# A change to a kernel

A Trainium2 kernel in raw Bass. Each change is traced through the code before it is run; then its result is given, and at the end why.

## The inputs

From the reference program:

~~~python
D_MODEL = 2048
BATCH = 1
SEQ = 256
DEPTH = 1
HEAD_DIM = 128
ATTN_WIDTH = 3 * D_MODEL // 4
N_ATTN_HEADS = ATTN_WIDTH // HEAD_DIM
ATTN_GROUPS = ((128, 1), (512, 4), (2048, 16))
N_GROUPS = len(ATTN_GROUPS)
HEADS_PER_GROUP = N_ATTN_HEADS // N_GROUPS
ATTN_OUT_WIDTH = HEADS_PER_GROUP * HEAD_DIM
BAND = 128
ROPE_THETA = 10000.0
POOL_WIDTH = D_MODEL // 4
POOL_WINDOWS = (2, 4, 8, 16)
POOL_GROUP = POOL_WIDTH // len(POOL_WINDOWS)
IN_WIDTH = 3 * ATTN_WIDTH + POOL_WIDTH + 2 * D_MODEL
PEER_HEADS = 8
PEER_QUERY_DIM = 256
PEER_HALF = PEER_QUERY_DIM // 2
PEER_N_KEYS = 128
PEER_N_EXPERTS = PEER_N_KEYS * PEER_N_KEYS
PEER_TOPK = 16
PEER_CHUNK = 128
EPS = 1e-6
CTX_LEN = 256
GRID_W = 64
DA_HEADS = 8
DA_HALF = HEAD_DIM // 2
MLA_HEADS = 8
MLA_NOPE = 128
MLA_ROPE = 64
MLA_V = 128
Q_RANK = 384
KV_RANK = 256
ROPE_DIM = 64
ROPE_BASE = 10000.0
D_FF = 5632
CONV_W = 3
N_MOD = 6
Q_BLOCK = 128
DA_WIDTH = DA_HEADS * HEAD_DIM
MLA_WIDTH = MLA_HEADS * MLA_V
def setup_inputs(seed=0):
    out = dict(first_inputs(seed))
    for name, value in second_inputs(seed + 1).items():
        if name != "x":
            out[name + "_2"] = value
    return out
def setup_inputs(seed=0):
    import zlib
    import numpy as np
    out = dict(_drawn_inputs(seed))
    spreads = {}
    factors = {'ada_b': 3.513,
     'norm1_g': 8.0,
     'pool_scale': 3.372,
     'norm2_g': 6.858,
     'final_g': 2.877,
     'norm1_w_2': 7.817,
     'q_norm_w_2': 8.0,
     'kv_norm_w_2': 8.0,
     'w_uq_2': 3.122,
     'lambda_q1_2': 4.538,
     'lambda_q2_2': 8.0,
     'lambda_k2_2': 8.0,
     'subln_w_2': 17.28,
     'norm2_w_2': 3.768,
     'conv_b_2': 8.0}
    for name, (base, spread) in spreads.items():
        noise = np.random.default_rng([zlib.crc32(name.encode()), seed]).standard_normal(out[name].shape)
        drawn = base * np.exp(spread * noise) if base else spread * noise
        out[name] = jnp.asarray(drawn.astype(out[name].dtype))
    for name, factor in factors.items():
        out[name] = (out[name] * factor).astype(out[name].dtype)
    return out
~~~

## The kernel

This version passes the check below. Parts that the changes do not touch are left out, as marked.

~~~python
from contextlib import ExitStack
import numpy as np
import concourse.bass as bass
from concourse import mybir
ALU = mybir.AluOpType
ACT = mybir.ActivationFunctionType
AX = mybir.AxisListType.X
F32 = mybir.dt.float32
F32R = mybir.dt.float32r
U32 = mybir.dt.uint32
P = 128
T = 256
D = 2048
KC = D // P
EPS = 1e-6
# ... lines 16 to 31 left out
CTX = 256
TA = CTX + T
H2 = 8
# ... lines 35 to 38 left out
RING = 4
BANKS = 4
U = 8
PIECES = 4
APART = 64 / 1024
DEEP = 2 * PIECES
PB = 4
OHT, OHB = 4, 4
TWO = 2
# ... lines 48 to 60 stand in the diff
MIX_AFTER = 35
SPLIT, USED = {}, {}
# ... lines 63 to 69 stand in the diff
    _t += _tiles * _pieces
    _n += _tiles * _pieces - _outs
CONST = {}
_t = 0
for _name, _n in (("mask0", 3 * P), ("mask1", 3 * T), ("cos1", T), ("sin1", T), ("perm1", P),
                  ("ident", P), ("cos2", T), ("sin2", T), ("perm2", P), ("iota", P), ("rcount", 4 * T), ("ones", P)):
# ... lines 76 to 87 left out
NORMS = (("a1", KC, T, D, True), ("kv", 2, TA, 2 * P, False), ("q", 3, T, 3 * P, False))
NORM_AT = {n[0]: i for i, n in enumerate(NORMS)}
RUN = {"b1": 0, "a2": 1, "ctx": 2, "b2": 3, "f2": 4}
# ... lines 91 to 93 left out
def before(name, what):
    ahead = NORMS[:NORM_AT[name]]
    if what == "squares":
        return sum(max(1, n[1] // 4) for n in ahead)
    if what == "scaled":
        return sum(n[1] for n in ahead)
    return sum(n[1] for n in ahead if n[4])
class Chain:
    def __init__(self, eng, sem):
        self.eng, self.sem, self.n, self.turn = eng, sem, 0, None
# ... lines 104 to 106 left out
    def sync(self):
        if self.turn is None:
            self.eng.wait_ge(self.sem, self.n)
        else:
            base, i, per = self.turn
            self.eng.wait_ge(self.sem, i * per + (base + self.n))
# ... lines 113 to 116 left out
        self.turn = (self.n, i, per)
        self.n = 0
    def leave(self, turns):
        base, _, per = self.turn
        assert self.n == per, (self.n, per)
        self.n, self.turn = base + per * turns, None
def build_program(nc, A, out):
    with ExitStack() as ctx:
# ... lines 125 to 138 left out
        rs = sb("rs", [P, TA])
# ... lines 140 to 142 left out
        cb = sb("cb", [P, 2, D])
# ... lines 144 to 146 left out
        ring_low = nc.alloc_sbuf_tensor_at("ring_low", [P, RING, D], F32R, offset=nc.lookup_mloc("ring").addr)[:]
        def split_room(name, kb, *shape):
            return nc.alloc_sbuf_tensor_at(name, [P, *shape], F32R, offset=arena_at + int(kb * 1024))[:]
        ps = ctx.enter_context(nc.psum_tensor("ps", [P, 8, 512], F32))
        gates_dram = nc.dram_tensor("gates_scratch", (NG, P, NBLK, 16 * BLK), F32, kind="Internal").ap()
        def room(kb, *shape, dt=F32):
            n = int(np.prod(shape))
            at = int(kb * 256)
            assert at + n <= 105 * 256, (kb, shape)
            v = arena[:, at:at + n]
            if dt is not F32:
                v = v.bitcast(dt)
            if len(shape) == 2:
                return v.rearrange("p (a b) -> p a b", a=shape[0])
            if len(shape) == 3:
                return v.rearrange("p (a b c) -> p a b c", a=shape[0], b=shape[1])
            return v
        def cst(name):
            return const[:, CONST[name][0]:CONST[name][1]]
        def vc(name):
            return vec[:, VEC[name][0]:VEC[name][1]]
# ... lines 168 to 217 left out
        X2 = nc.alloc_sbuf_tensor_at("x2", [P, KC, TA], F32, offset=arena_at + 81 * 1024)[:]
        X2L, X2H = split_room("x2_low", 81, KC, TA), split_room("x2_high", 49, KC, TA)
        W2 = split_room("w_parts_2", 113 + APART, DEEP, PB * P)
        q2 = room(0, H2, T)
        k2 = room(8, H2, TA)
# ... lines 223 to 232 stand in the diff
        adaf = ada[:, :, :].rearrange("p a b -> p (a b)")
        prob = [adaf[:, 1024 * j:1024 * j + 1024].rearrange("p (a b) -> p a b", a=2) for j in range(3)]
        wt2 = [adaf[:, 3072 + 512 * j:3584 + 512 * j] for j in range(2)]
        rs8 = room(0, H2, T)
        sq8 = room(8, H2, T)
        ML, MH = split_room("heads_low", 16 + 2 * APART, KC, T), split_room("heads_high", 32 + 2 * APART, KC, T)
        WO2 = split_room("w_parts_out_2", APART, DEEP, PB * P)
        HH, HL = split_room("hidden_high", 32, FF, T), split_room("hidden_low", 92 + 2 * APART, FF, T)
        WF = split_room("w_parts_ff", 76 + APART, DEEP, PB * P)
        gp = [const[:, 264 * j:264 * j + T + 2] for j in range(2)]
        gc = [const[:, 528 + T * j:528 + T * (j + 1)] for j in range(2)]
        def rope_step(n):
            if n < 4:
# ... lines 246 to 256 stand in the diff
                if p == 6:
                    return None, i * (per // 4) + (OUTS["down"] + n)
                return i * (11 * per // 4) + (3 + USED["down"] + 11 * n + (p - 6 if p >= 7 else p - 5)), None
            if j == PIECES - 1:
                return None, i * per + (OUTS[stage_name] + u - 1)
            return i * (3 * per) + (USED[stage_name] + 3 * u + j - 2), None
        w_slot = [sem(f"w_slot{j}") for j in range(RING)]
        acc_full = sem("acc_full")
        acc_free = sem("acc_free")
# ... lines 266 to 280 left out
        squared = sem("squared")
        summed = sem("summed")
        var_ready = sem("var_ready")
        std_ready = sem("std_ready")
        scaled = sem("scaled")
        shifted = sem("shifted")
        rotated = sem("rotated")
        roped = sem("roped")
# ... lines 289 to 305 left out
        final_ready = sem("final_ready")
# ... lines 307 to 341 left out
        def _(sp):
            def load(slot, src, made, n=D):
                if made is not None:
                    sp.wait_ge(acc_full, made)
                sp.dma_start(ring[:, slot % RING, 0:n], src).then_inc(w_slot[slot % RING], 16)
            sp.dma_start(cb[:, 0, :], A["c"]).then_inc(c_in, 16)
            for t in range(32):
                if t >= 8:
                    sp.wait_ge(a0_used, t - 7)
                sp.dma_start(ada0[t % 8], A["ada"][t]).then_inc(a0_slot[t % 8], 16)
                if t == 8:
                    sp.dma_start(hT[:], A["x"]).then_inc(x_in, 16)
                if t == 16:
                    sp.dma_start(cst("ones"), A["const"][:, CONST["ones"][0]:]).then_inc(const_in, 16)
                    sp.dma_start(vec[:], A["vec"]).then_inc(const_in, 16)
            for u in range(RING):
                load(u, A["w_in"][u], None)
            sp.dma_start(const[:, 0:CONST["ones"][0]], A["const"][:, 0:CONST["ones"][0]]).then_inc(tables_in, 16)
            sp.dma_start(mixw, A["pool_mix"]).then_inc(tables_in, 16)
# ... lines 361 to 371 left out
            first = OUTS["peer"] + 1 - RING
            with sp.Fori(0, NG) as i:
                for u in range(32):
                    src = A["peer_down"] if u < 16 else A["peer_up"]
                    load(u, src[i * 16 + u % 16], i * 32 + (first + u))
            first = OUTS["q2"] + 1 - RING
            with sp.Fori(0, 3) as i:
                for u in range(U):
# ... lines 380 to 392 stand in the diff
                    load(u, A["w_up_2"][i * RING + u], i * RING + (first + u))
            for u in range(RING):
                load(u, A["w_down_2"][u], first + 88 + u, 11 * P)
            with sp.Fori(0, KC - 1) as i:
                for u in range(RING):
                    if u < 3:
                        sp.wait_ge(piece_used, i * 11 + (PIECES - 1 + USED["down"] + 3 * u + 3))
                    load(u, A["w_down_2"][i * 4 + (4 + u)], None if u < 3 else i + (OUTS["down"] + 1), 11 * P)
            for b in range(4):
                sp.wait_ge(final_ready, KC + 4 * (b + 1))
# ... lines 403 to 405 left out
        def _(pool_e):
            def ada_load(tile, slot, src):
                pool_e.wait_ge(a_free, tile + 1)
                pool_e.dma_start(ada[:, slot, :], src).then_inc(a_slot[slot], 16)
# ... lines 410 to 413 left out
            pool_e.wait_ge(acc_full, OUTS["wq"])
            pool_e.dma_start(keys, A["keys"]).then_inc(keys_in, 16)
# ... lines 416 to 423 left out
            pool_e.dma_start(cb[:, 0, :], A["c_2"]).then_inc(c2_in, 16)
            pool_e.dma_start(cb[:, 1, :], A["c_ctx_2"]).then_inc(c2_in, 16)
# ... lines 426 to 434 left out
            pool_e.wait_ge(acc_full, OUTS["peer"] + 32 * (NG - 1) + 16)
            pool_e.dma_start(ctxT, A["ctx"]).then_inc(ctx_in, 16)
        @block.scalar
        def _(act):
            ch = Chain(act, act_done)
            def act_fn(*a, **k):
                return nc.scalar.activation(*a, **k)
            def norm(name, src, sqd, dst, shift=None, cols=T, high_to=None, also_high=None):
                i, n = NORM_AT[name], NORMS[NORM_AT[name]][1]
                for b in range(max(1, n // 4)):
                    w = min(4, n)
                    act_fn(sqd[:, 4 * b:4 * b + w, :], src[:, 4 * b:4 * b + w, :], ACT.Square).then_inc(squared, 1)
                act.wait_ge(var_ready, i + 1)
                act_fn(rs[:, 0:cols], rs[:, 0:cols], ACT.Sqrt).then_inc(std_ready, 1)
                if shift is not None:
                    for k in range(n):
                        act.wait_ge(scaled, before(name, "scaled") + k + 1)
                        act_fn(dst[:, k, :] if high_to is None else high_to[:, k, :], dst[:, k, :], ACT.Identity,
                               bias=shift[:, k:k + 1]).then_inc(shifted, 1)
                if also_high is not None:
                    act.wait_ge(shifted, before(name, "shifted") + n)
                    for b in range(4):
                        act_fn(also_high[:, 4 * b:4 * b + 4, :], dst[:, 4 * b:4 * b + 4, :], ACT.Copy)\
                            .then_inc(xh_ready, 1)
# ... lines 459 to 465 left out
            def shift_high(name, z, x, xh, gain, shift, blocks=range(4)):
                at = KC * RUN[name]
# ... lines 468 to 474 left out
            def high(parts, stage_name, i, per, u, slot, n=PIECES * PB, pieces=PIECES, fresh=False):
# ... lines 476 to 517 left out
            for k in range(36):
# ... lines 519 to 522 left out
                else:
                    to = ga[:, k - 4, :] if k < 20 else gb[:, k - 20, :]
# ... lines 525 to 571 left out
            for n in range(16):
# ... lines 573 to 576 left out
                act.wait_ge(acc_full, o + 1)
# ... lines 578 to 581 left out
            for tb in range(2):
                act.wait_ge(cand_ready, tb + 1)
                act_fn(ids[:, 2, :].rearrange("p (h k) -> p h k", h=EH), cv, ACT.Exp).then_inc(gate_exp, 1)
                act.wait_ge(ids_turned, tb + 1)
# ... lines 586 to 598 left out
            act_fn(cb[:, 0, :], cb[:, 0, :], ACT.Silu).then_inc(c_silu, 1)
            act_fn(cb[:, 1, :], cb[:, 1, :], ACT.Silu).then_inc(c_silu, 1)
            act.wait_ge(g_stored[0], 16 + 16 * NBLK // 2)
            act.wait_ge(g_stored[1], 16 + 16 * NBLK // 2)
            def gelu(i, u):
                act.wait_ge(acc_full, i * 32 + (OUTS["peer"] + u + 1))
# ... lines 605 to 609 left out
                        tile_in("peer", i, 32, u + 1)
# ... lines 611 to 619 left out
            def squares_of(c):
                act.wait_ge(acc_free, BANKS + OUTS["peer"] + 32 * (NG - 1) + 16 + c + 1)
# ... lines 622 to 624 left out
                tile_in("peer", 0, 32, u)
# ... lines 626 to 632 left out
            act_fn(rs[:, T:2 * T], rs[:, T:2 * T], ACT.Sqrt).then_inc(root_first, 1)
            shift_high("a2", sq_h, X2[:, :, CTX:], X2H[:, :, CTX:], coef_f, mod2[:, 0:KC])
            act.wait_ge(ctx_in, 16)
            for b in range(4):
                square(sq_ctx[:, 4 * b:4 * b + 4, :], ctxT[:, 4 * b:4 * b + 4, :])
            def out_copy(o, to, n=T):
                act.wait_ge(acc_full, o + 1)
                src = ps[:, o % BANKS, 0:n]
# ... lines 641 to 646 stand in the diff
                if n + 1 < 30:
                    name, u = in2_tile(n + 1)
                    tile_in("in2", 0, 0, n + 1)
                    high(W2, name, 0, 0, u, (n + 1) % RING)
                if n == 2:
                    root("ctx")
# ... lines 653 to 658 stand in the diff
                    out_copy(OUTS[name] + u, q2[:, u, :]).then_inc(acc_free, 1)
                elif name == "k2":
                    out_copy(OUTS[name] + u, k2[:, u, :], TA).then_inc(acc_free, 1)
                elif name == "c2":
                    to = ckv[:, u, :] if u < 2 else kr if u == 2 else cq[:, u - 3, :]
                    out_copy(OUTS[name] + u, to, TA if u < 3 else T).then_inc(acc_free, 1)
                elif u % 2:
                    act.wait_ge(acc_full, OUTS[name] + u + 1)
# ... lines 667 to 680 stand in the diff
                two = u < 16
                act.wait_ge(max_ready, 8 + 1 + u + 1)
                for j in range(2 if two else 1):
                    c = 4 * (u % 3) + j
                    ins = act_fn(prob[u % 3][:, j, :], ps[:, 2 * (u % 3) + j, :], ACT.Exp,
# ... lines 686 to 693 left out
            def stage_out(u):
                head, qb = u // 2, u % 2
                act.wait_ge(o_ready, 8 + u + 1)
                cols, src = slice(qb * P, (qb + 1) * P), ps[:, 7, (u % 2) * P:(u % 2 + 1) * P]
                if u >= 16:
                    act_fn(mix[:, head, cols], src, ACT.Copy).then_inc(mix_raw, 1)
                    act_fn(MH[:, head, cols], src, ACT.Copy).then_inc(o_copied, 1)
                else:
                    act_fn(mix[:, head, cols], src, ACT.Copy).then_inc(o_copied, 1)
            stage_exp(0)
            for s in range(32 + 1):
# ... lines 705 to 710 left out
                if s in (17, 18):
                    four = slice(4 * (s - 17), 4 * (s - 17) + 4)
                    act.wait_ge(o_copied, 8 + 16)
                    act_fn(sq8[:, four, :], mix[:, four, :], ACT.Square).then_inc(sub_sq, 1)
                if s == 23:
                    act.wait_ge(sub_var, 2)
                    act_fn(rs8, rs8, ACT.Sqrt).then_inc(sub_std, 1)
# ... lines 718 to 722 left out
                    tile_in("wo2", 0, 0, 0)
                    high(WO2, "wo2", 0, 0, 0, 0)
            for n in range(1, KC + 3):
                if n < 16:
                    tile_in("wo2", 0, 0, n)
                    high(WO2, "wo2", 0, 0, n, n % RING)
                elif n < 18:
                    tile_in("up", 0, U, n - 16)
# ... lines 731 to 733 left out
                if n >= 3:
                    c = n - 3
                    act.wait_ge(acc_free, BANKS + OUTS["wo2"] + c + 1)
# ... lines 737 to 739 left out
            def gate_row(i, p):
                act.wait_ge(acc_full, i * U + (OUTS["up"] + 2 * p + 1))
# ... lines 742 to 750 left out
                        tile_in("up", i, U, u + 1)
# ... lines 752 to 759 left out
            def down_high(i, u):
                act.wait_ge(w_slot[u % RING], i * (16 * 16 // RING) + 16 * ((TILES["down"] + u) // RING + 1))
# ... lines 762 to 765 left out
            for u in range(16):
                down_high(3, u)
                if u in (2, 4, 6):
                    c = 2 * (u - 2)
                    act.wait_ge(acc_free, BANKS + OUTS["down"] + c + 4)
                    square(X[:, c:c + 4, :], hT[:, c:c + 4, :])
                if u in (9, 13):
                    c = 12 + (u - 9) // 4
                    act.wait_ge(acc_free, BANKS + OUTS["down"] + c + 1)
                    square(X[:, c, :], hT[:, c, :])
            root_table()
            for c in (14, 15):
                act.wait_ge(acc_free, BANKS + OUTS["down"] + c + 1)
                square(X[:, c, :], hT[:, c, :])
            root("f2")
        @block.tensor
        def _(pe):
            mm = nc.tensor.matmul
# ... lines 784 to 794 stand in the diff
                    ins = mm(to, ring[:, slot % RING, (at + k) * P:(at + k + 1) * P], moving(k),
                             start=(k == 0), stop=(k == n - 1))
                return ins
            def one(tile, o, emit):
                pe.wait_ge(w_slot[tile % RING], 16 * (tile // RING + 1))
# ... lines 800 to 807 left out
            def piece(to, parts, m, wait, slot, at, first, n, high, low, k_all):
                pe.wait_ge(lo_ready, wait)
                for b in range(n):
                    k = first + b
                    w_high = parts[:, m, b * P:(b + 1) * P]
                    w_low = ring_low[:, slot, (at + b) * P:(at + b + 1) * P]
                    mm(to, w_high, high(k), start=(k == 0), stop=False)
# ... lines 815 to 825 stand in the diff
                    pe.wait_ge(xl_ready, x_low + j + 1)
                    for t in range(2):
                        if j == 0:
                            bank(OUTS[name] + t)
                        ins = piece(to[t], parts, PIECES * t + j,
                                    i * (per * PIECES) + (16 + SPLIT[name] + PIECES * t + j + 1),
                                    t, PB * j, PB * j, PB, high, low, KC)
                        if j == PIECES - 1:
                            ins.then_inc(acc_full, 1)
# ... lines 835 to 843 left out
            def split_summed(name, parts, high, low, run):
                for u in range(16):
                    bank(OUTS[name] + u)
                    split_tile(name, 0, 0, u, ps[:, (OUTS[name] + u) % BANKS, 0:T], parts,
                               lambda k: high[:, k, :], lambda k: low[:, k, :])
                    if u >= 2:
# ... lines 850 to 856 stand in the diff
                        pe.wait_ge(lo_ready, i * (per * PIECES) + (16 + SPLIT[name] + PIECES * u + j + 1))
                        for tb in range(tbs):
                            to, tok = bank_of(tb), slice(tb * P, (tb + 1) * P)
                            for b in range(2):
# ... lines 861 to 867 stand in the diff
                                ins = mm(to, high[:, k, tok], w_low, start=False, stop=(k == KC - 1),
                                         skip_group_check=True)
                        ins.then_inc(piece_used if j < PIECES - 1 else acc_full, 1)
            pe.wait_ge(const_in, 32)
            norm_sum("a1", X, KC)
# ... lines 873 to 880 left out
            for m in range(HEADS // 2):
# ... lines 882 to 884 left out
                for n in (2 * m, 2 * m + 1):
                    if n >= 2:
                        pe.wait_ge(roped, n - 1)
                    mm(ps[:, 4 + n % 2, :], cst("perm1"), qk[:, 2 * n:2 * n + 2, :], start=True, stop=True)\
                        .then_inc(rotated, 1)
            def s1(u):
                hs, qb = u // 2, u % 2
                if u == 0:
                    pe.wait_ge(roped, 12)
# ... lines 894 to 923 left out
            for k in range(36):
                o = OUTS["gate"] + k + (4 if k > MIX_AFTER else 0)
                one(TILES["gate"] + k, o,
                    lambda s, b: blocks(ps[:, b, 0:T], s, KC, lambda c: X[:, c, :]).then_inc(acc_full, 1))
                if k == MIX_AFTER:
                    pe.wait_ge(pooled, 1)
                    for g in range(4):
                        o = OUTS["gate"] + MIX_AFTER + 1 + g
                        bank(o)
                        mm(ps[:, o % BANKS, 0:T], mixw[:, g, :], pads[2][:, g, PAD:], start=True, stop=True)\
                            .then_inc(acc_full, 1)
# ... lines 935 to 944 left out
            for t in range(8):
                src = attn if t % 2 == 0 else pool
                pe.wait_ge(w_slot[t % RING], 16 * ((TILES["branch"] + t) // RING + 1))
                for n in range(4):
                    o = OUTS["branch"] + 4 * t + n
                    bank(o)
                    blocks(ps[:, o % BANKS, 0:T], t, 4, lambda c: src[:, c, :], at=4 * n).then_inc(acc_full, 1)
# ... lines 952 to 974 left out
            for tb in range(2):
                pe.wait_ge(ids_ready, tb + 1)
                if tb:
                    pe.wait_ge(ids_copied, tb)
# ... lines 979 to 990 left out
            def expert_tile(i, u):
                pe.wait_ge(acc_free, i * 32 + (OUTS["peer"] + u + 1))
                xh, xl = (XH, XL) if u < 16 else (ATH, ATL)
                for j in range(PIECES):
                    if u == 16:
                        pe.wait_ge(at_ready, i * 16 + (PB * (j + 1) + TWO))
# ... lines 997 to 999 left out
                    ins.then_inc(piece_used if j < PIECES - 1 else acc_full, 1)
# ... lines 1001 to 1005 left out
                    expert_tile(i, u)
            for u in range(32):
                expert_tile(NG - 1, u)
                if u >= 18:
# ... lines 1010 to 1020 stand in the diff
                sum_squares("ctx", c, c // 4 + 1, sq_ctx, last=(c == KC - 1))
            for u in range(2, 8):
# ... lines 1023 to 1044 stand in the diff
                for n in range(8):
                    o = OUTS["ukv"] + 8 * t + n
                    bank(o)
                    if t == 0:
                        ins = blocks(ps[:, o % BANKS, :], tile, 2, lambda k: ckv[:, k, :], at=2 * n)
# ... lines 1050 to 1069 stand in the diff
                    pe.wait_ge(roped, 12 + 13)
                if u >= 3:
                    pe.wait_ge(exp_ready, 8 + u - 2)
                cols = slice(qb * P, (qb + 1) * P)
                if u < 16:
# ... lines 1075 to 1121 left out
            def up_tiles(i, first):
                for u in range(first, U):
                    pe.wait_ge(acc_free, i * U + (OUTS["up"] + 2 * (u // 2) + 2))
                    for j in range(PIECES):
# ... lines 1126 to 1128 left out
                        ins.then_inc(piece_used if j < PIECES - 1 else acc_full, 1)
# ... lines 1130 to 1133 left out
            def down_tiles(i, last=False):
                for n in range(4):
                    pe.wait_ge(acc_free, i * 4 + (OUTS["down"] + n + 1))
                    for p in range(12):
# ... lines 1138 to 1142 left out
                        ins.then_inc(piece_used if p < 11 else acc_full, 1)
# ... lines 1144 to 1153 left out
        def _(dve):
            ch = Chain(dve, dve_done)
            vv = nc.vector
            def ada_row(slot, wait, c_row, to):
                dve.wait_ge(a_slot[slot], wait)
                vv.tensor_tensor_reduce(ada[:, slot, :], ada[:, slot, :], c_row, 1.0, 0.0, ALU.mult, ALU.add,
# ... lines 1160 to 1170 stand in the diff
                for k in range(n):
                    vv.scalar_tensor_tensor(dst[:, k, :], src[:, k, :], gain[:, k:k + 1], rs[:, 0:cols],
                                            ALU.mult, ALU.mult).then_inc(scaled, 1)
                dve.wait_ge(scaled, before(name, "scaled") + n)
            def gain_of(scale, g):
                ch.link(vv.scalar_tensor_tensor(coef[:], scale, 1.0, g, ALU.add, ALU.mult))
            def mean(name):
                dve.wait_ge(sum_ready, RUN[name] + 1)
                vv.tensor_scalar(rs[:, 0:T], ps[:, 4, 0:T], 1.0 / D, EPS, ALU.mult, ALU.add).then_inc(mean_ready, 1)
# ... lines 1180 to 1209 left out
            def low(parts, ready, u, slot, n=PIECES * PB, pieces=PIECES):
                for j in range(pieces):
                    w = min(PB, n - PB * j) * P
                    m = (pieces * u + j) % DEEP
                    cols = slice(j * PB * P, j * PB * P + w)
# ... lines 1215 to 1242 left out
            def rope(step, rot_n, bankn, chunk, w, a, b, cos, sin):
                dve.wait_ge(rotated, rot_n + 1)
                ch.tick(vv.tensor_tensor(a, ps[:, bankn, 0:w].rearrange("p (a b) -> p a b", b=T), sin, ALU.mult))
                ch.link(vv.tensor_tensor(b, chunk, cos, ALU.mult))
                vv.tensor_tensor(chunk, a, b, ALU.add).then_inc(roped, 1)
                dve.wait_ge(roped, rot_n + 1)
            def both(name, n):
                return cst(name).unsqueeze(1).broadcast_to([P, n, T])
            dve.wait_ge(tables_in, 32)
            at = 56
# ... lines 1253 to 1267 left out
            def pool_rows():
# ... lines 1269 to 1271 left out
                for level in range(4):
                    to = pads[1 + level % 2]
# ... lines 1274 to 1355 left out
            for n in range(2, 16 + 4):
                if n < 16:
                    low(WP, SPLIT["wq"] + PIECES * n + 1, n, n % RING)
                if n >= 4:
                    h, tb = (n - 4) // 2, n % 2
# ... lines 1361 to 1406 left out
            with dve.Fori(0, NBLK) as i:
                for j in range(OHB):
                    tok = bass.ds(i * 16 + OHT * j, OHT)
                    dve.wait_ge(g_full, i * OHB + (j + 1))
                    many = iota.unsqueeze(1).broadcast_to([P, OHT, P])
# ... lines 1412 to 1425 left out
            def expert_out(i, u):
                dve.wait_ge(acc_full, i * 32 + (OUTS["peer"] + 16 + u + 1))
                vv.scalar_tensor_tensor(hT[:, u, :], ps[:, u % BANKS, 0:T], mod1[:, 80 + u:81 + u], hT[:, u, :],
                                        ALU.mult, ALU.add).then_inc(acc_free, 1)
            def peer_turn(i, last=False):
                for u in range(1, 33):
# ... lines 1432 to 1446 left out
                    if r is not None:
                        m = r // 2 if r < 8 else r - 4
                        slot = m % 2
                        dve.wait_ge(a_slot[slot], i * 96 + 16 * ((64 + m) // 2 + 1))
# ... lines 1451 to 1453 left out
                        else:
                            vv.tensor_tensor_reduce(ada[:, slot, :], ada[:, slot, :], cb[:, 0, :], 1.0, 0.0,
                                                    ALU.mult, ALU.add, modt[:, m:m + 1]).then_inc(a_free, 1)
# ... lines 1457 to 1465 left out
                dve.wait_ge(acc_free, i * 32 + (BANKS + OUTS["peer"] + 32))
# ... lines 1467 to 1477 left out
            peer_turn(NG - 1, last=True)
            dve.wait_ge(sum_ready, RUN["a2"] + 1)
            ch.link(vv.tensor_scalar(rs[:, T:2 * T], ps[:, 4, 0:T], 1.0 / D, EPS, ALU.mult, ALU.add))
            vv.scalar_tensor_tensor(rs[:, 0:T], rs[:, T:2 * T], EPS * D, ps[:, 5, 0:T], ALU.mult, ALU.add)\
# ... lines 1482 to 1487 stand in the diff
            for n in range(2, 30):
                low(W2, SPLIT["q2"] + PIECES * n + 1, n, n % RING)
                if n == 2:
                    mean("ctx")
# ... lines 1492 to 1495 left out
                if n in (5, 6):
                    for b in range(2 * (n - 5), 2 * (n - 5) + 2):
                        x_low("ctx", X2[:, :, 0:CTX], X2H[:, :, 0:CTX], X2L[:, :, 0:CTX], b)
                if n == 8:
                    dve.wait_ge(root_first, 1)
                    ch.link(vv.reciprocal(rs[:, T:2 * T], rs[:, T:2 * T]))
# ... lines 1502 to 1525 stand in the diff
                dve.wait_ge(s_ready, 8 + u + 1)
                if u >= 3:
                    dve.wait_ge(p_ready, 8 + u - 2)
                m = small[:, 4 * (u % 3):4 * (u % 3) + two]
                ch.link(vv.tensor_reduce(m, ps[:, b:b + two, :], AX, ALU.max))
                vv.tensor_scalar(m, m, -(SM_DA if two == 2 else SM_MLA), None, ALU.mult).then_inc(max_ready, 1)
            def prob2(u):
# ... lines 1533 to 1537 left out
                if two == 2:
# ... lines 1539 to 1541 left out
                    vv.scalar_tensor_tensor(w[:, 0, :], w[:, 0, :], small[:, s0:s0 + 1], w[:, 1, :],
                                            ALU.mult, ALU.add).then_inc(p_ready, 1)
# ... lines 1544 to 1557 left out
            for s in range(32):
# ... lines 1559 to 1561 left out
                if s in (20, 22):
# ... lines 1563 to 1566 left out
                    vv.tensor_scalar(rs8[:, 4 * b + 2:4 * b + 4, :].rearrange("p a b -> p (a b)"), ps[:, 3, :],
                                     1.0 / P, EPS, ALU.mult, ALU.add).then_inc(sub_var, 1)
# ... lines 1569 to 1586 left out
            for n in range(1, 17):
                low(WO2 if n < 15 else WF, SPLIT["wo2"] + PIECES * (n + 1) + 1, n + 1, (n + 1) % RING)
                c, o = n - 1, OUTS["wo2"] + n - 1
                dve.wait_ge(acc_full, o + 1)
# ... lines 1591 to 1635 left out
                vv.scalar_tensor_tensor(hT[:, c, :], ps[:, (OUTS["down"] + n) % BANKS, 0:T],
                                        mod2[:, bass.ds(i * 4 + 80 + n, 1)] if not isinstance(i, int) else
                                        mod2[:, 4 * i + 80 + n:4 * i + 81 + n], hT[:, c, :],
                                        ALU.mult, ALU.add).then_inc(acc_free, 1)
# ... lines 1640 to 1653 left out
            for c in range(KC):
                vv.scalar_tensor_tensor(hT[:, c, :], hT[:, c, :], vc("final_w_2")[:, c:c + 1], rs[:, 0:T],
                                        ALU.mult, ALU.mult).then_inc(final_ready, 1)
def tiled(w):
    k, n = w.shape
    return w.reshape(k // P, P, n // P, P).transpose(2, 1, 0, 3).reshape(n // P, P, k)
def tiled_values(w):
    k, n = w.shape
    return w.reshape(2, KC // 2, P, n // (2 * P), 2 * P).transpose(3, 0, 2, 1, 4).reshape(n // P, P, k)
# ... lines 1663 to 1667 left out
def constants():
# ... lines 1669 to 1693 left out
    low = p % 32 < 16
# ... lines 1695 to 1700 left out
def kernel(**inputs):
# ... lines 1702 to 1707 left out
    for name, (lo, hi) in VEC.items():
# ... lines 1709 to 1715 left out
    def wide(w, n):
        t = tiled(w)
        return t.reshape(t.shape[0] // n, n, P, t.shape[2]).transpose(0, 2, 1, 3).reshape(-1, P, n * t.shape[2])
    wa, wp = wide(a["w_attn_branch"][0], 4), wide(a["w_pool_branch"][0], 4)
    w1, w2 = a["w_in"][0], a["w_in_2"][0]
    zeros = np.zeros((D, 64), np.float32)
# ... lines 1722 to 1728 stand in the diff
    arrays = {
        "x": chunks(a["x"][0]),
        "ctx": chunks(a["ctx_2"][0]),
        "c": spread(a["c"]),
        "c_2": spread(a["c_2"]),
# ... lines 1734 to 1737 left out
        "ada": np.concatenate([rows1, rows2[order]], axis=0),
        "w_in": np.concatenate([tiled(w1[:, :3072]), tiled_values(w1[:, 3072:4608]), tiled(w1[:, 4608:])], axis=0),
        "w_branch": np.stack([wa, wp], axis=1).reshape(8, P, D),
        "w_out": tiled(a["w_out"][0]),
        "peer_wq": tiled(a["peer_wq"][0]),
# ... lines 1743 to 1749 stand in the diff
        "w_up_2": tiled(up),
        "w_down_2": down,
    }
    arrays = {k: np.ascontiguousarray(v) for k, v in arrays.items()}
    nc = bacc.Bacc("TRN2", target_bir_lowering=False, num_devices=1)
    A = {k: nc.dram_tensor(f"in_{k}", v.shape, F32, kind="ExternalInput").ap() for k, v in arrays.items()}
# ... lines 1756 to 1759 left out
~~~

## The check

Each version is built for the chip and then run in the instruction-level simulator with its race detector on. The run must end, and the outputs must be finite and agree with the reference within bounds. A version can fail by a data race, a semaphore race, a deadlock, NaN or inf, wrong values, a read of memory that it has not written, or a refusal by the build. The simulator fills memory that was never written with NaN and refuses most reads of bytes that still belong to an earlier tile.

## Change 1, to the kernel above

~~~diff
--- before.py
+++ after.py
@@ -48,13 +48,13 @@
 TILES = {}
 _t = 0
 for _name, _n in (("qk", 24), ("v", 12), ("gate", 36), ("branch", 8), ("wo", 16), ("wq", 16),
-                  ("peer", 256), ("in2", 30), ("ukv", 2), ("uq", 4), ("wo2", 16), ("up", 88), ("down", 64)):
+                  ("peer", 256), ("in2", 30), ("uq", 4), ("ukv", 2), ("wo2", 16), ("up", 88), ("down", 64)):
     TILES[_name] = _t
     _t += _n
 OUTS = {}
 _t = 0
 for _name, _n in (("qk", 24), ("v", 12), ("gate", 40), ("branch", 32), ("wo", 16), ("wq", 16),
-                  ("peer", 256), ("q2", 8), ("k2", 8), ("v2", 8), ("c2", 6), ("ukv", 16), ("uq", 16),
+                  ("peer", 256), ("q2", 8), ("c2", 6), ("k2", 8), ("v2", 8), ("uq", 16), ("ukv", 16),
                   ("wo2", 16), ("up", 88), ("down", 16), ("end", 0)):
     OUTS[_name] = _t
     _t += _n
@@ -63,7 +63,7 @@
 _t = _n = 0
 for _name, _tiles, _pieces, _outs in (("qk", 24, 4, 24), ("v", 12, 4, 12), ("wo", 16, 4, 16),
                                       ("wq", 16, 4, 16), ("peer", 256, 4, 256), ("q2", 8, 4, 8),
-                                      ("k2", 8, 4, 8), ("v2", 8, 4, 8), ("c2", 6, 4, 6), ("wo2", 16, 4, 16),
+                                      ("c2", 6, 4, 6), ("k2", 8, 4, 8), ("v2", 8, 4, 8), ("wo2", 16, 4, 16),
                                       ("up", 88, 4, 88),
                                       ("down", 64, 3, 16)):
     SPLIT[_name], USED[_name] = _t, _n
@@ -223,10 +223,12 @@
         v2 = room(24, 4, H2 * P)
         cq = room(40, 3, T)
         ckv = room(43, 2, TA)
-        kr = room(47 + 2 * APART, TA)
+        kr = room(47, TA)
         vm = room(49 + 2 * APART, 4, H2 * P)
-        sq2 = room(65 + 2 * APART, 4, T)
-        rope2 = [room(65 + 2 * APART + 2 * j, 2, T) for j in range(2)]
+        spare2 = cb[:, 1, 64:]
+        sq_kv = spare2[:, 0:2 * TA].rearrange("p (a b) -> p a b", a=2)
+        sq_q = spare2[:, 2 * TA:2 * TA + 3 * T].rearrange("p (a b) -> p a b", a=3)
+        rope2 = [spare2[:, 2 * T * j:2 * T * (j + 1)].rearrange("p (a b) -> p a b", a=2) for j in range(2)]
         kn = room(72, H2, TA)
         qm = room(88, 2 * H2, T)
         mix = cb[:, :, :].rearrange("p a (b c) -> p (a b) c", c=T)
@@ -246,11 +248,14 @@
                 return q2[:, 2 * n:2 * n + 2, :], 2 * T
             if n < 8:
                 return k2[:, 2 * (n - 4):2 * (n - 4) + 2, CTX:], 2 * T
-            if n < 12:
-                return qm[:, H2 + 2 * (n - 8):H2 + 2 * (n - 8) + 2, :], 2 * T
-            return kr[:, CTX:].unsqueeze(1), T
+            if n == 8:
+                return kr[:, CTX:].unsqueeze(1), T
+            return qm[:, H2 + 2 * (n - 9):H2 + 2 * (n - 9) + 2, :], 2 * T
         def in2_tile(n):
-            return ("q2", "k2", "v2", "c2")[n // 8], n % 8
+            for name, many in (("q2", 8), ("c2", 6), ("k2", 8), ("v2", 8)):
+                if n < many:
+                    return name, n
+                n -= many
         def at_free(stage_name, i, per, u, j):
             if stage_name == "down":
                 n, p = u // 4, 3 * (u % 4) + j
@@ -380,13 +385,14 @@
                     load(u, A["w_in_2"][i * U + u], i * U + (first + u))
             for u in range(24, 30):
                 load(u, A["w_in_2"][u], first + u)
+            for t in range(4):
+                load(TILES["uq"] + t, A["w_uq_2"][t], first + 30 + t, 12 * P)
             for t in range(2):
-                load(TILES["ukv"] + t, A["w_ukv_2"][t], first + 30 + t)
-            for t in range(4):
-                load(TILES["uq"] + t, A["w_uq_2"][t], OUTS["ukv"] if t < 2 else OUTS["ukv"] + 8 * (t - 1), 12 * P)
+                load(TILES["ukv"] + t, A["w_ukv_2"][t], OUTS["uq"] + 4 * (t + 1))
             for t in range(16):
                 load(TILES["wo2"] + t, A["w_o_2"][t],
-                     OUTS["uq"] + 4 * (t + 1) if t < RING else OUTS["wo2"] + t + 1 - RING)
+                     (OUTS["uq"] + 12, OUTS["uq"] + 16, OUTS["ukv"] + 8, OUTS["ukv"] + 16)[t] if t < RING
+                     else OUTS["wo2"] + t + 1 - RING)
             first = OUTS["up"] + 1 - RING
             with sp.Fori(0, 88 // RING) as i:
                 for u in range(RING):
@@ -641,6 +647,9 @@
                 if len(to.shape) == 3:
                     src = src.rearrange("p (a b) -> p a b", a=to.shape[1])
                 return act_fn(to, src, ACT.Copy)
+            def root_of(name, cols):
+                act.wait_ge(var_ready, NORM_AT[name] + 1)
+                act_fn(rs[:, 0:cols], rs[:, 0:cols], ACT.Sqrt).then_inc(std_ready, 1)
             for n in range(31):
                 if not n:
                     continue
@@ -653,6 +662,10 @@
                 if n in (4, 5):
                     shift_high("ctx", ctxT, X2[:, :, 0:CTX], X2H[:, :, 0:CTX], coef, modc[:, 0:KC],
                                range(2 * (n - 4), 2 * (n - 4) + 2))
+                if n == 18:
+                    root_of("kv", TA)
+                if n == 19:
+                    root_of("q", T)
                 name, u = in2_tile(n - 1)
                 bank_at = (OUTS[name] + u) % BANKS
                 if name == "q2":
@@ -667,14 +680,15 @@
                     act_fn(v2[:, :, (u // 2) * T:(u // 2 + 1) * T],
                            ps[:, bank_at - 1:bank_at + 1, :].rearrange("p a (b c) -> p (a b) c", c=T), ACT.Copy)\
                         .then_inc(acc_free, 2)
-            act.wait_ge(acc_free, BANKS + OUTS["ukv"])
-            norm("kv", ckv, kn[:, 0:2, :], None, cols=TA)
-            norm("q", cq, sq2[:, 0:3, :], None)
+                if n == 15:
+                    act.wait_ge(acc_free, BANKS + OUTS["c2"] + 6)
+                    act_fn(sq_kv, ckv, ACT.Square).then_inc(squared, 1)
+                    act_fn(sq_q, cq, ACT.Square).then_inc(squared, 1)
+            for n in range(16):
+                out_copy(OUTS["uq"] + n, qm[:, (n + 8) % 16, :], T).then_inc(acc_free, 1)
             for n in range(16):
                 to = kn[:, n, :] if n < 8 else vm[:, :, (n - 8) * P:(n - 7) * P]
                 out_copy(OUTS["ukv"] + n, to, TA).then_inc(acc_free, 1)
-            for n in range(16):
-                out_copy(OUTS["uq"] + n, qm[:, n, :], T).then_inc(acc_free, 1)
             act.wait_ge(max_ready, 8 + 1)
             act_fn(small[:, 12:14], small[:, 12:14], ACT.Exp).then_inc(lam_exp, 1)
             def stage_exp(u):
@@ -784,11 +798,11 @@
             ones, ident = cst("ones"), cst("ident")
             def bank(o):
                 pe.wait_ge(acc_free, o + 1)
-            def norm_sum(name, sqd, n, cols=T):
+            def norm_sum(name, sqd, n, cols=T, b=4):
                 for k in range(n):
                     if k % 4 == 0:
                         pe.wait_ge(squared, before(name, "squares") + k // 4 + 1)
-                    ins = mm(ps[:, 4, 0:cols], ones, sqd[:, k, :], start=(k == 0), stop=(k == n - 1))
+                    ins = mm(ps[:, b, 0:cols], ones, sqd[:, k, :], start=(k == 0), stop=(k == n - 1))
                 ins.then_inc(summed, 1)
             def blocks(to, slot, n, moving, at=0):
                 for k in range(n):
@@ -815,11 +829,11 @@
                     mm(to, w_high, low(k), start=False, stop=False)
                     ins = mm(to, w_low, high(k), start=False, stop=(k == k_all - 1))
                 return ins
-            def split_tile(name, i, per, u, to, parts, high, low):
+            def split_tile(name, i, per, u, to, parts, high, low, slot=None):
                 for j in range(PIECES):
                     ins = piece(to, parts, (PIECES * u + j) % DEEP,
                                 i * (per * PIECES) + (16 + SPLIT[name] + PIECES * u + j + 1),
-                                u % RING, PB * j, PB * j, PB, high, low, KC)
+                                u % RING if slot is None else slot, PB * j, PB * j, PB, high, low, KC)
                     ins.then_inc(piece_used if j < PIECES - 1 else acc_full, 1)
             def split_pair(name, i, per, parts, to, high, low, x_low):
                 for j in range(PIECES):
@@ -850,7 +864,7 @@
                         sum_squares(run, u - 2, u - 1, sq1)
                 for c in (KC - 2, KC - 1):
                     sum_squares(run, c, c + 1, sq1, last=(c == KC - 1))
-            def split_values(name, i, per, m, bank_of, parts, high, low, tbs):
+            def split_values(name, i, per, m, bank_of, parts, high, low, tbs, turn=0):
                 for t in range(2):
                     u = 2 * m + t
                     for j in range(PIECES):
@@ -861,7 +875,7 @@
                                 k = 8 * t + 2 * j + b
                                 cols = slice(b * 2 * P, (b + 1) * 2 * P)
                                 w_high = parts[:, (PIECES * u + j) % DEEP, cols]
-                                w_low = ring_low[:, u % RING, j * PB * P + cols.start:j * PB * P + cols.stop]
+                                w_low = ring_low[:, (u + turn) % RING, j * PB * P + cols.start:j * PB * P + cols.stop]
                                 mm(to, high[:, k, tok], w_high, start=(k == 0 and tb % 2 == 0), stop=False,
                                    skip_group_check=True)
                                 mm(to, low[:, k, tok], w_high, start=False, stop=False, skip_group_check=True)
@@ -1010,11 +1024,6 @@
                     sum_both(u - 18)
             for c in (14, 15):
                 sum_both(c)
-            def loop_in2(name, turn):
-                with pe.Fori(0, 2) as i:
-                    for u in range(4):
-                        pe.wait_ge(acc_free, i * 4 + (OUTS[name] + u + 1))
-                        turn(i, u)
             x_high, x_low = (lambda k: X2H[:, k, CTX:]), (lambda k: X2L[:, k, CTX:])
             split_pair("q2", 0, 0, W2, [ps[:, t, 0:T] for t in range(2)], x_high, x_low, X_LOW["a2"])
             for c in range(KC):
@@ -1023,22 +1032,48 @@
                 bank(OUTS["q2"] + u)
                 split_tile("q2", 0, 0, u, ps[:, u % BANKS, 0:T], W2, x_high, x_low)
             pe.wait_ge(xl_ready, X_LOW["ctx"] + 4)
-            loop_in2("k2", lambda i, u: split_tile("k2", i, 4, u, ps[:, u, :], W2, lambda k: X2H[:, k, :],
-                                                   lambda k: X2L[:, k, :]))
-            with pe.Fori(0, 2) as i:
-                for m in range(2):
-                    pe.wait_ge(acc_free, i * 4 + (OUTS["v2"] + 2 * m + 2))
-                    split_values("v2", i, 4, m, lambda tb: ps[:, 2 * m + tb // 2, (tb % 2) * T:(tb % 2 + 1) * T],
-                                 W2, X2H, X2L, 4)
             for n in range(6):
                 o, lo = OUTS["c2"] + n, 0 if n < 3 else CTX
                 bank(o)
                 split_tile("c2", 0, 0, n, ps[:, o % BANKS, 0:TA - lo], W2, lambda k: X2H[:, k, lo:],
-                           lambda k: X2L[:, k, lo:])
-            norm_sum("kv", kn[:, 0:2, :], 2, TA)
-            pe.wait_ge(var_ready, NORM_AT["kv"] + 1)
-            norm_sum("q", sq2, 3)
-            pe.wait_ge(scaled, before("q", "scaled"))
+                           lambda k: X2L[:, k, lo:], n % RING)
+            for n in range(8):
+                o = OUTS["k2"] + n
+                bank(o)
+                split_tile("k2", 0, 0, n, ps[:, o % BANKS, :], W2, lambda k: X2H[:, k, :], lambda k: X2L[:, k, :],
+                           (14 + n) % RING)
+                if n == 2:
+                    norm_sum("kv", sq_kv, 2, TA)
+                    norm_sum("q", sq_q, 3, b=5)
+            def turn_rope(n):
+                if n >= 2:
+                    pe.wait_ge(roped, 12 + n - 1)
+                src, w = rope_step(n)
+                mm(ps[:, 4 + n % 2, 0:w], cst("perm2"), src, start=True, stop=True).then_inc(rotated, 1)
+            for m in range(4):
+                bank(OUTS["v2"] + 2 * m + 1)
+                split_values("v2", 0, 0, m,
+                             lambda tb: ps[:, (OUTS["v2"] + 2 * m + tb // 2) % BANKS, (tb % 2) * T:(tb % 2 + 1) * T],
+                             W2, X2H, X2L, 4, turn=22)
+                if m == 0:
+                    pe.wait_ge(acc_free, BANKS + OUTS["v2"])
+                    pe.wait_ge(var_ready, NORM_AT["q"] + 1)
+                turn_rope(2 * m)
+                turn_rope(2 * m + 1)
+            pe.wait_ge(scaled, before("q", "scaled") + 3)
+            for t in range(4):
+                tile = TILES["uq"] + t
+                pe.wait_ge(w_slot[tile % RING], 16 * (tile // RING + 1))
+                for n in range(4):
+                    o = OUTS["uq"] + 4 * t + n
+                    bank(o)
+                    blocks(ps[:, o % BANKS, 0:T], tile, 3, lambda k: cq[:, k, :], at=3 * n).then_inc(acc_full, 1)
+                if t == 1:
+                    turn_rope(8)
+                if t > 1:
+                    pe.wait_ge(acc_free, BANKS + OUTS["uq"] + 8)
+                    turn_rope(2 * t + 5)
+                    turn_rope(2 * t + 6)
             for t in range(2):
                 tile = TILES["ukv"] + t
                 pe.wait_ge(w_slot[tile % RING], 16 * (tile // RING + 1))
@@ -1050,20 +1085,7 @@
                     else:
                         ins = tokens_first(tile % RING, o % BANKS, ckv, 2, 4, at=2 * n)
                     ins.then_inc(acc_full, 1)
-            pe.wait_ge(scaled, before("q", "scaled") + 3)
-            for t in range(4):
-                tile = TILES["uq"] + t
-                pe.wait_ge(w_slot[tile % RING], 16 * (tile // RING + 1))
-                for n in range(4):
-                    o = OUTS["uq"] + 4 * t + n
-                    bank(o)
-                    blocks(ps[:, o % BANKS, 0:T], tile, 3, lambda k: cq[:, k, :], at=3 * n).then_inc(acc_full, 1)
             pe.wait_ge(acc_free, BANKS + OUTS["wo2"])
-            for n in range(13):
-                if n >= 2:
-                    pe.wait_ge(roped, 12 + n - 1)
-                src, w = rope_step(n)
-                mm(ps[:, 4 + n % 2, 0:w], cst("perm2"), src, start=True, stop=True).then_inc(rotated, 1)
             def s2(u):
                 h, qb = (u // 2) % 8, u % 2
                 if u == 0:
@@ -1160,11 +1182,11 @@
                                         to).then_inc(a_free, 1)
             def ada_static(tile, to):
                 ada_row(tile % 2, 16 * ((tile - 32) // 2 + 1), cb[:, 0, :], to)
-            def norm(name, src, dst, gain, shift_cols=None, cols=T):
+            def norm(name, src, dst, gain, shift_cols=None, cols=T, b=4):
                 i = NORM_AT[name]
                 _, n, _, width, _ = NORMS[i]
                 dve.wait_ge(summed, i + 1)
-                vv.tensor_scalar(rs[:, 0:cols], ps[:, 4, 0:cols], 1.0 / width, EPS, ALU.mult, ALU.add)\
+                vv.tensor_scalar(rs[:, 0:cols], ps[:, b, 0:cols], 1.0 / width, EPS, ALU.mult, ALU.add)\
                     .then_inc(var_ready, 1)
                 dve.wait_ge(std_ready, i + 1)
                 ch.link(vv.reciprocal(rs[:, 0:cols], rs[:, 0:cols]))
@@ -1482,6 +1504,11 @@
                 .then_inc(mean_ready, 1)
             invert("a2")
             split_unit("a2", hT, sq_h, X2[:, :, CTX:], X2H[:, :, CTX:], X2L[:, :, CTX:])
+            def turn_rope(n):
+                src, w = rope_step(n)
+                m = w // T
+                rope(n, 12 + n, 4 + n % 2, src, w, rope2[0][:, 0:m, :], rope2[1][:, 0:m, :],
+                     both("cos2", m), both("sin2", m))
             def to_next(c):
                 vv.scalar_tensor_tensor(hT[:, c, :], hT[:, c, :], vc("final_g")[:, c:c + 1], rs[:, T:2 * T],
                                         ALU.mult, ALU.mult).then_inc(final_ready, 1)
@@ -1502,24 +1529,28 @@
                 if 10 <= n < 18:
                     to_next(2 * n - 20)
                     to_next(2 * n - 19)
-            dve.wait_ge(final_ready, KC)
-            norm("kv", ckv, ckv, vc("kv_norm_w_2"), cols=TA)
-            norm("q", cq, cq, vc("q_norm_w_2"))
+                if n == 19:
+                    dve.wait_ge(final_ready, KC)
+                    norm("kv", ckv, ckv, vc("kv_norm_w_2"), cols=TA)
+                if n == 20:
+                    norm("q", cq, cq, vc("q_norm_w_2"), b=5)
+                if n in (25, 27, 29):
+                    turn_rope(n - 25)
+                    turn_rope(n - 24)
+            turn_rope(6)
+            turn_rope(7)
             for j in range(2):
                 ch.tick(vv.tensor_tensor_reduce(vc(f"lambda_q{j + 1}_2"), vc(f"lambda_q{j + 1}_2"),
                                                 vc(f"lambda_k{j + 1}_2"), 1.0, 0.0, ALU.mult, ALU.add,
                                                 small[:, 12 + j:13 + j]))
             ch.sync()
             dve.sem_inc(max_ready, 1)
+            for n in range(8, 13):
+                turn_rope(n)
             dve.wait_ge(lam_exp, 1)
             ch.link(vv.tensor_tensor(small[:, 14:15], small[:, 13:14], small[:, 12:13], ALU.subtract))
             ch.link(vv.tensor_scalar(small[:, 14:15], small[:, 14:15], -LAMBDA_INIT, None, ALU.add))
             dve.wait_ge(acc_free, BANKS + OUTS["wo2"])
-            for n in range(13):
-                src, w = rope_step(n)
-                m = w // T
-                rope(n, 12 + n, 4 + n % 2, src, w, rope2[0][:, 0:m, :], rope2[1][:, 0:m, :],
-                     both("cos2", m), both("sin2", m))
             def max2(u):
                 two = 2 if u < 16 else 1
                 b = 2 * (u % 3)
@@ -1722,7 +1753,7 @@
     w2 = np.concatenate([w2[:, :3072], w2[:, 3456:3712], w2[:, 3712:], zeros, w2[:, 3072:3456]], axis=1)
     uq = a["w_uq_2"][0].reshape(384, H2, 192)
     uq_rope = np.concatenate([uq[:, :, P:], np.zeros((384, H2, 64), np.float32)], axis=2)
-    uq = np.concatenate([uq[:, :, :P].reshape(384, -1), uq_rope.reshape(384, -1)], axis=1)
+    uq = np.concatenate([uq_rope.reshape(384, -1), uq[:, :, :P].reshape(384, -1)], axis=1)
     ukv = a["w_ukv_2"][0].reshape(256, H2, 2, P).transpose(0, 2, 1, 3).reshape(256, 2 * D // 2)
     up = a["w_up_2"][0].reshape(D, 2, FF, P).transpose(0, 2, 1, 3).reshape(D, 2 * FF * P)
     down = tiled(a["w_down_2"][0]).reshape(KC, P, 4, 11 * P).transpose(0, 2, 1, 3).reshape(4 * KC, P, 11 * P)
@@ -1743,7 +1774,8 @@
         "keys": a["peer_keys"][0].transpose(3, 0, 1, 2).reshape(P, KC, NKEY),
         "peer_down": a["peer_down"][0].reshape(NKEY, NKEY, KC, P).transpose(1, 3, 2, 0).reshape(NKEY, P, D),
         "peer_up": a["peer_up"][0].reshape(NKEY, NG, 16, KC, P).transpose(1, 3, 0, 2, 4).reshape(NKEY, P, D),
-        "w_in_2": np.concatenate([tiled(w2[:, :2048]), tiled_values(w2[:, 2048:3072]), tiled(w2[:, 3072:])], axis=0),
+        "w_in_2": np.concatenate([tiled(w2[:, :1024]), tiled(w2[:, 3072:]), tiled(w2[:, 1024:2048]),
+                                  tiled_values(w2[:, 2048:3072])], axis=0),
         "w_ukv_2": wide(ukv, 8),
         "w_uq_2": wide(uq, 4),
         "w_o_2": tiled(a["w_o_2"][0]),
~~~

### Trace

1. The diff, in order.
- TILES: uq before ukv. OUTS: q2, c2, k2, v2, uq, ukv. SPLIT and USED: c2 moves after q2.
- Buffers: `kr` to room(47); `sq_kv`, `sq_q` and `rope2` go into `cb[:, 1, 64:]`.
- `rope_step`: kr becomes n=8 and the qm ropes 9..12. `in2_tile` becomes a search.
- SP: uq is loaded before ukv, with new waits for ukv and wo2.
- ScalarE: `root_of` at n=18 and 19, squares at n=15, uq copies before ukv copies.
- PE: `norm_sum` gets a bank, `split_tile` a slot, `split_values` a turn; in2 is unrolled; ropes are interleaved.
- VectorE: norms at n=19 and 20, ropes at n=25, 27, 29 and after.
- Host: the uq and `w_in_2` layouts follow the new order.

2. Numbers. TILES: in2 368, uq 398, ukv 402, wo2 404. OUTS: q2 396, c2 404, k2 410, v2 418, uq 426, ukv 442, wo2 458. Totals are unchanged. Ring slots: uq 2,3,0,1; ukv 2,3; wo2 starts at 0.

3. Do PE slots and parts agree with the producers? `low(W2, ..., n, n % RING)` uses the stream index n. c2 tile n is stream 8+n, slot n%4. k2 uses `(14 + n) % RING`, v2 uses `turn=22`; both match. Parts index (4u+j)%8 needs only parity, and 8, 14 and 22 are even. SPLIT offsets from q2 are 32, 56 and 88, which equal 4 times the stream index. The `at_free` counts are continuous likewise. This agrees.

4. Can a ring load overwrite a live tile? uq t waits for acc_full 423+t, the end of stream tile 26+t, the former user of its slot. ukv t waits 426+4(t+1), the end of uq tile t. wo2 waits 438, 442, 450 and 458 for slots 0,1,2,3, last used by uq 2, uq 3, ukv 0 and ukv 1. Every overwrite is covered.

5. PSUM for outputs. k2 writes bank o%4, starting at 2, and `out_copy` reads o%BANKS. v2 m=0 writes banks 2,3; ScalarE at u=1 has bank_at=3 and reads 2:4. m=1 takes 0,1. `bank(OUTS["v2"] + 2 * m + 1)` for m=2 waits acc_free 424, which is 420 evacuations, including the pair from m=0. Closed.

6. Banks 4 and 5. kv sums into 4, q into 5. The older ctx and a2 sums there were read by VectorE before the x_low work that PE awaits through `xl_ready`. Ropes then write banks 4 and 5: before rope 0 PE waits `var_ready` 3, posted by the q `tensor_scalar`; kv's came earlier. Rope n waits roped 12+n-1, so its bank's last reader is done.

7. Does the norm interleave deadlock? ScalarE n=15: own evacuations through acc_free 414, then two squares (squared 5 and 6). PE sums after stream tile 16, whose bank needs 409 evacuations. ScalarE n=18 issues high(19), then waits var_ready 2. VectorE n=19 does low(19), for which high(19) has been issued, waits summed 2, then posts var_ready. high(19) needs only pieces of tile 17, whose low parts and bank do not depend on the norm. At n=19 and 20 the same pattern holds for q. No cycle.

8. `rs`: `to_next` uses rs[T:2T] for n=10..17. Does kv's 512-wide write race? `dve.wait_ge(final_ready, KC)` precedes it. q's write follows `dve.wait_ge(scaled, ...)` of kv. `scaled` reaches 21, and PE waits before("q")+3 = 18+3 = 21 ahead of uq, which also covers ckv for ukv.

9. Rope interleave. VectorE n=25 does ropes 0 and 1; PE issued both after m=0 (tiles 22, 23). PE m=1 needs low 24 and 25, then ropes 2 and 3 wait roped 13 and 14, from VectorE n=25. VectorE n=27 needs ropes 2 and 3; low(26) and low(27) need tiles 24 and 25, already issued before those ropes. m=2 and m=3 repeat this; ropes 6 and 7 are consumed after the loop. Sources: PE waits acc_free BANKS+418, so q2, kr and k2 are copied. Rope 8 comes after uq t=1. Ropes 9..12 wait BANKS+434, the first eight uq outputs, which go to qm 8..15. ScalarE's uq copies have no wait on `roped` of their own. VectorE posts max_ready before ropes 8..12, and waits lam_exp after. No cycle.

10. Scratch. `spare2` has 1984 columns; sq_kv 1024 plus sq_q 768 make 1792. rope2 takes 0:1024, over sq_kv; VectorE has waited summed 3 through norm q, so PE has read the squares. `cb[:, 1, :]` held c_ctx_2 for modc, whose use in `shift_high` at n=4,5 precedes n=15. `mix` covers cb, but stage_out comes after the ropes through s2's `roped` wait. Who uses columns 0:64 is not printed.

11. Arena. c2 is now copied while X2H is still read. cq 40..43, ckv 43..47, kr 47..49 KB; X2H begins at 49, so the move of kr clears it. Earlier tenants of 40..49 KB are in left-out lines, but c2 outputs follow the `xl_ready` wait for ctx on PE, after those phases. uq copies to qm (88..104) lie over X2L: acc_full 427 comes after all v2 matmuls, which complete in program order per the Trainium skill's "TensorE: Matmul & The Clock Gate".

12. kr against `heads_high`. MH spans 32.125..48.125 KB; chunk 14 ends at 47.125, so kr's first 128 bytes (32 tokens) now lie under chunk 14, columns 224:256, written by stage_out(29). Formerly the first overlap was chunk 15 at stage_out(30). Does s2(31) finish reading kr before stage_out(29)? That act waits o_ready 8+30, set by PE's output for u=29. s2(u) waits only exp_ready 8+u-2, i.e. exp of u-3, and uses three bank pairs `2*(u%3)`, so the printed lines suit scores issued ahead of outputs. If s2(31) is issued before output 29, PE order closes it. The loop is left out, so this stays a small risk.

13. Host data. w2 columns 3072: are the six c2 tiles; the concatenation gives q, c2, k, v. uq is rope first; `qm[:, (n + 8) % 16, :]` puts rope in 8..15 and nope in 0..7. `rope_step` 9 reads qm 8,9. This is consistent.

14. Weighing: counts, slots, banks and layouts close on printed lines. The riskiest new access is kr's 128 bytes under MH chunk 14, closed by o_ready behind PE's in-order scores, provided scores run two stages ahead. The forecast is a pass.

Verdict before the run: it passes the check (chance of passing: 77 in 100).

### Result

The version passed the check. It also gave the right result on a Trainium2 chip.

## Why change 1 passed

A near version read memory that it had not written, or went out of bounds:

~~~text
RuntimeError: Attempt to read data for sbuf tensor x2_high_63 (id: 35) accessed memory that's potentially conflicting with
  - arena (line 126, 
~~~

From that version to this one:

~~~diff
--- before.py
+++ after.py
@@ -224,5 +224,5 @@
         cq = room(40, 3, T)
         ckv = room(43, 2, TA)
-        kr = room(47 + 2 * APART, TA)
+        kr = room(47, TA)
         vm = room(49 + 2 * APART, 4, H2 * P)
         spare2 = cb[:, 1, 64:]
@@ -1531,4 +1531,5 @@
                     to_next(2 * n - 19)
                 if n == 19:
+                    dve.wait_ge(final_ready, KC)
                     norm("kv", ckv, ckv, vc("kv_norm_w_2"), cols=TA)
                 if n == 20:
@@ -1539,5 +1540,4 @@
             turn_rope(6)
             turn_rope(7)
-            dve.wait_ge(final_ready, KC)
             for j in range(2):
                 ch.tick(vv.tensor_tensor_reduce(vc(f"lambda_q{j + 1}_2"), vc(f"lambda_q{j + 1}_2"),
~~~

The deciding rule comes from the code and the near version's message: of two buffers placed on the arena's bytes, one must not be written over bytes of the other that are still to be read. The change runs c2 before k2 and v2, so `out_copy` fills `kr` while `X2H` is still to be read.

`kr` has 512 F32 columns, 2 KiB. `room(47, TA)` gives 47 to 49 KiB, ending where `split_room("x2_high", 49, KC, TA)` begins.

The near version kept `room(47 + 2 * APART, TA)`. As 2 * APART is 0.125 KiB, it ended 128 bytes inside `X2H`: chunk 0, columns 0 to 31. The message says a read of `x2_high` met bytes conflicting with `arena`. The reader is likely a k2 matmul on `X2H[:, k, :]`; the message, which is cut off where it is printed, names neither the instruction nor `kr` in the part shown.

The kernel before the change had the same overlap. There c2 came last, and its tiles after the `kr` one read only from column `CTX`, so those bytes were dead.

The other differing line, `dve.wait_ge(final_ready, KC)` before the kv norm, puts the last `to_next` reads of `rs[:, T:2 * T]` ahead of the write to `rs[:, 0:cols]`. The message does not concern it; that line alone is not run.

The trace in hindsight. The forecast was right. Step 11 decided it: "kr 47..49 KB; X2H begins at 49, so the move of kr clears it", the very overlap that stopped the near version. Step 8 named the other differing line, the `final_ready` wait. Steps 10 and 11 left the users of `cb` columns 0 to 63 and earlier arena tenants to left-out lines. Step 12 rested on a left-out PE loop: 128 bytes of `kr` lie under chunk 14 of `heads_high`, safe if the last scores are issued before output 29. The simulator pass settles these for the checker; the chip run gave the right result, which alone does not prove the order.

To carry over. When a producer is moved ahead of other readers of a shared arena, recompute the byte range of each buffer it fills, padding included, against every view still to be read; an overlap that was harmless when the producer ran last becomes live.
